# A change to a kernel

A Trainium2 kernel in raw Bass for eight cores. Each change is traced through the code before it is run; then its result is given, and at the end why.

## The inputs

From the reference program:

~~~python
D_MODEL = 1024
BATCH = 1
SEQ = 1024
DEPTH = 1
CHUNK = 64
Q_BLOCK = 128
HEAD_DIM = 64
NORM_EPS = 1e-6
DA_HEADS = 4
DA_QK_WIDTH = DA_HEADS * 2 * HEAD_DIM
DA_V_WIDTH = DA_HEADS * 2 * HEAD_DIM
SW_HEADS = 8
SW_KV_HEADS = 2
SW_WINDOW = 128
SW_PREV_CHUNKS = SW_WINDOW // CHUNK - 1
SW_Q_WIDTH = SW_HEADS * HEAD_DIM
SW_KV_WIDTH = SW_KV_HEADS * HEAD_DIM
SSM_INNER = D_MODEL
SSM_HEAD_DIM = 64
SSM_HEADS = SSM_INNER // SSM_HEAD_DIM
SSM_GROUPS = 2
SSM_STATE = 128
SSM_CONV = 4
SSM_CONV_DIM = SSM_INNER + 2 * SSM_GROUPS * SSM_STATE
MLP_HIDDEN = 4 * D_MODEL
N_BRANCHES = 3
IN_SPLITS = (DA_QK_WIDTH, DA_QK_WIDTH, DA_V_WIDTH,
             SW_Q_WIDTH, SW_KV_WIDTH, SW_KV_WIDTH,
             SSM_INNER, SSM_CONV_DIM, SSM_HEADS,
             N_BRANCHES * D_MODEL)
D_IN_PROJ = sum(IN_SPLITS)
BRANCH_WIDTHS = (DA_V_WIDTH, SW_Q_WIDTH, SSM_INNER)
BRANCH_IN = sum(BRANCH_WIDTHS)
N_ALIBI_HEADS = SW_HEADS + DA_HEADS
SW_SLOPES = ALIBI_SLOPES[:SW_HEADS]
~~~

The reference program's inputs, by name, type and shape, before any split over the cores:

~~~text
x: float32 [1, 1024, 1024]
c: float32 [1, 1024]
ada_w: float32 [1, 1024, 6144]
ada_b: float32 [1, 6144]
norm_mix_g: float32 [1, 1024]
w_in: float32 [1, 1024, 7952]
da_lambda_q1: float32 [1, 64]
da_lambda_k1: float32 [1, 64]
da_lambda_q2: float32 [1, 64]
da_lambda_k2: float32 [1, 64]
da_subln_g: float32 [1, 128]
sw_sinks: float32 [1, 8]
ssm_conv_w: float32 [1, 4, 1536]
ssm_conv_b: float32 [1, 1536]
ssm_dt_bias: float32 [1, 16]
ssm_A_log: float32 [1, 16]
ssm_D: float32 [1, 16]
ssm_norm_g: float32 [1, 1024]
w_branch: float32 [1, 2048, 1024]
w_out: float32 [1, 1024, 1024]
norm_mlp_g: float32 [1, 1024]
w_mlp1: float32 [1, 1024, 4096]
w_mlp2: float32 [1, 4096, 1024]
final_norm_g: float32 [1024]
~~~

## The kernel

This version passes the check below. Parts that the changes do not touch are left out, as marked.

~~~python
from contextlib import ExitStack
import numpy as np
import concourse.bass as bass
from concourse import mybir
F32 = mybir.dt.float32
F32R = mybir.dt.float32r
ALU = mybir.AluOpType
ACT = mybir.ActivationFunctionType
AX = mybir.AxisListType
CORES = 8
P = 128
T = 1024
D = 1024
KT = D // P
NB = T // P
OWN = T - P
HALF = 512
EPS = 1e-6
HD = 64
DA_HEADS = 4
# ... lines 21 to 25 left out
TAPS = 4
LAM_INIT = 0.8 - 0.6 * 1.0
DA_OUT = 1.0 - LAM_INIT
SCALE = HD ** -0.5
NEG = -1.0e30
CW = P + TAPS
# ... lines 32 to 52 left out
UNITS = [u for _, us in JOB_UNITS for u in us]
_at = UNITS.index("out00")
UNITS[_at:_at + 8] = [f"out{h}{2 * part + i}" for part in range(2) for h in range(2) for i in range(2)]
UNIT = {u: n for n, u in enumerate(UNITS)}
UNITS_OF = {name: [UNIT[u] for u in us] for name, us in JOB_UNITS}
LAST_UNIT = {}
for _j, _name in enumerate(JOBS):
    LAST_UNIT[_name] = max([UNIT[u] for _, us in JOB_UNITS[:_j + 1] for u in us])
N_UNITS = len(UNITS)
RAW = 4
MORE_RAW = 6
RAW_STAGES = [(0, RAW), ((UNIT["gate_a00"] + RAW) // RAW * RAW, RAW + 3)]
RAW_STAGES.append((RAW_STAGES[1][0] + 2 * RAW_STAGES[1][1], RAW + MORE_RAW))
RAW_SLOT, RAW_LOAD = [], []
for _n in range(N_UNITS):
    _from, _count = [stage for stage in RAW_STAGES if stage[0] <= _n][-1]
    RAW_SLOT.append((_n - _from) % _count)
    RAW_LOAD.append(RAW_SLOT.count(RAW_SLOT[-1]))
SPLIT = 5
WHOLE = [UNIT[u] for name, us in JOB_UNITS if name in ("branch_a0", "branch_a1") for u in us]
SPLIT_UNITS = [n for n in range(N_UNITS) if n not in WHOLE]
SPLIT_COUNT = [sum(m not in WHOLE for m in range(n + 1)) for n in range(N_UNITS)]
ADA_SUMS = [(s, h) for s in range(2, 6) for h in range(2)]
ADA_PIECES = 4
ADA_RING = 4
MIX_PIECES = 2 * KT
MIX_BUFFERS = 8
# ... lines 80 to 93 stand in the diff
_c = {True: 0, False: 0}
for _n in range(N_UNITS):
    _c[lo_on_pool(_n)] += _n not in WHOLE
    LO_COUNT.append(_c[lo_on_pool(_n)])
C_GMIX, C_GMLP, C_GSSM = 0, 8, 16
# ... lines 99 to 110 left out
K_ID, K_TRI, K_LOW, K_SUM, K_ALL = 0, P, 2 * P, 3 * P, 3 * P + HEADS
CHANNEL_TILES = 16
class Steps:
    def __init__(self, eng, sem):
        self.eng, self.sem, self.k = eng, sem, 0
    def mark(self, ins):
        ins.then_inc(self.sem, 1)
        self.k += 1
    def settle(self):
        self.eng.wait_ge(self.sem, self.k)
def build(nc, x_in, x_own_in, mix_in, ada_in, w_in, dt_in, par_in, con_in, da_tab, sw_tab, lam_in, fin_in, out):
    with ExitStack() as ctx:
        def sb(name, shape, dt=F32):
            return ctx.enter_context(nc.sbuf_tensor(name, shape, dt))
        h_hi = sb("h_hi", [P, KT, T], F32R)
        h_lo = sb("h_lo", [P, KT, T], F32R)
# ... lines 127 to 129 left out
        area = sb("area", [P, 8, T])
        ring = sb("ring", [P, ADA_RING, T])
        gates = sb("gates", [P, 3, T])
        maps = sb("maps", [P, 3, T])
# ... lines 134 to 136 left out
        bias = sb("bias", [P, T])
# ... lines 138 to 143 left out
        ones = sb("ones", [P, P])
        eps = sb("eps", [P, 1])
        dt_shift = sb("dt_shift", [P, 1])
        mod = sb("mod", [P, MODS])
        a_mix = sb("a_mix", [P, KT])
        a_mlp = sb("a_mlp", [P, KT])
# ... lines 150 to 155 left out
        mxp = sb("mxp", [P, 4])
# ... lines 157 to 159 left out
        sums = sb("sums", [P, 8])
        id_ = con[:, K_ID:K_ID + P]
# ... lines 162 to 167 left out
        dtm = maps[:, 2, :].rearrange("p (n x) -> p n x", n=8)
        ssm_state = bias
        a_tiles = bias[:, 0:HALF]
        tok, xd, btok = (2, 3), (4, 5), (6, 7)
        raw_units = [raw[:, n] for n in range(RAW)] + [area[:, 0], area[:, 1], area[:, 2], swb[:], maps[:, 0], maps[:, 1]]
        residual_rows, gate_mix_rows, gate_mlp_rows = area[:, 6, :], area[:, 7, :], ybuf[:]
# ... lines 174 to 179 stand in the diff
        st0, ms = st[:, 0:HALF], st[:, HALF:T]
        mix_columns = ms[:, 3 * P:3 * P + 2 * KT]
        mod_columns = ms[:, 2 * P:2 * P + MODS]
        rstd = tr[:]
        x1_rstd = st[:, 0:P]
        square_sums = acc[1][:].rearrange("p (c x) -> p c x", c=NB)
        squares = [maps[:, 0], maps[:, 1], xtok[:]]
        partial_sums = [maps[:, 2], gates[:, 2]]
        w_dt = ybuf[:, HALF:HALF + 2 * KT * HEADS].rearrange("p (k h) -> p k h", k=KT)
        dt_shift_sum = st[:, HALF - 1:HALF]
        mix_buffers = [swb[:], bias[:], gates[:, 0], gates[:, 1]] + [ring[:, n] for n in range(ADA_RING)]
        S = {}
        for name in """par_in id_in con_in lam_in wdt_in x_in0 x_in1 x_in2 x_in3 x_in4 x_in5 x_in6 x_in7
            mix_in0 mix_in1 mix_in2 mix_in3 mix_in4 mix_in5 mix_in6 mix_in7 raw_in0 raw_in1 raw_in2 raw_in3
            raw_in4 raw_in5 raw_in6 raw_in7 raw_in8 raw_in9
            ada_in0 ada_in1 ada_in2 ada_in3 sw_tab_in da_tab_in x_own_in fin_in out_saved
            hi_ready lo_pool lo_dve unit_done v_done turn_done acc_free0 acc_free1
            dve_own ready lam_dots lam_exps sq_ready sq_used sq_sum sq_fed root_ready root_inverted root_spread x_scaled root_loaded
# ... lines 198 to 200 left out
            csb_ready l_masked l_exp m_ready g_ready ydiag_done yoff_done y_part y_gated y_sq y_root y_ready mod_rest
# ... lines 202 to 205 left out
            x1_ready x1_sq x1_ms x1_root x1_turned x2_scaled x2_hi x2_lo rows_spread rows_taken
            hid_ready hid_turned hid_hi hid_lo f_ready f_sq f_ms f_root f_gained f_inverted f_out f_out_act""".split():
            S[name] = ctx.enter_context(nc.semaphore(name))
        x_in_s = [S[f"x_in{n}"] for n in range(KT)]
        mix_s = [S[f"mix_in{n}"] for n in range(MIX_BUFFERS)]
        raw_s = [S[f"raw_in{n}"] for n in range(RAW + MORE_RAW)]
        ada_s = [S[f"ada_in{n}"] for n in range(ADA_RING)]
# ... lines 213 to 218 stand in the diff
            return raw_units[RAW_SLOT[n]]
        def raw_loaded(n):
            return raw_s[RAW_SLOT[n]], 16 * RAW_LOAD[n]
        def lo_ready(n):
            return (S["lo_pool"] if lo_on_pool(n) else S["lo_dve"]), LO_COUNT[n]
        def job_done(name):
            if name in ("v0", "v2"):
                return S["v_done"], int(name[1]) // 2 + 1
            if UNITS_OF[name]:
                return S["unit_done"], LAST_UNIT[name] + 1
            return S["turn_done"], 1 + sum(not UNITS_OF[j] and j[0] != "v" for j in JOBS[:JOB[name]])
        def freed(name):
            return acc_free[JOB[name] % 2], JOB[name] // 2 + 1
        def result(name):
            return acc[JOB[name] % 2]
# ... lines 234 to 239 left out
        def x1_tile(ap, k):
            return ap[:, k, 3 * P:4 * P]
# ... lines 242 to 245 left out
        def _(sp):
# ... lines 247 to 250 left out
            def ada_piece(p):
                slot = p % ADA_RING
                if p < ADA_RING:
                    sp.wait_ge(S["mix_fed"], MIX_PIECES - ADA_RING + p + 1)
                elif slot == ADA_PIECES - 1:
                    sp.wait_ge(S["ada_cols"], p // ADA_PIECES)
                else:
                    sp.wait_ge(S["ada_step"], p - ADA_RING + 2)
                sp.dma_start(ring[:, slot, :], ada_in[p]).then_inc(ada_s[slot], 16)
            def x_tiles(ks):
                for k in ks:
# ... lines 262 to 271 left out
                    weights(q // 4)
                if q == 7:
                    sp.dma_start(con[:, P:K_ALL], con_in[:, P:K_ALL]).then_inc(S["con_in"], 16)
                    sp.dma_start(ybuf[:, HALF:HALF + 2 * KT * HEADS], dt_in).then_inc(S["wdt_in"], 16)
# ... lines 276 to 283 stand in the diff
                elif raw_before(n) is not None:
                    sp.wait_ge(*lo_ready(raw_before(n)))
                else:
                    sp.wait_ge(*((S["scored"], 2), (S["scored"], 4), (S["scored"], 6), (S["pv_done"], 2),
                                 (S["da_turned"], 2), (S["da_turned"], 3))[RAW_SLOT[n] - RAW])
                sp.dma_start(raw_unit(n), w_in[n]).then_inc(raw_loaded(n)[0], 16)
                if n == UNIT["z10"]:
                    sp.wait_ge(S["x_scaled"], 2 * KT)
                    sp.dma_start(maps[:, 0:2, :].rearrange("p a t -> p (a t)"), sw_tab).then_inc(S["sw_tab_in"], 16)
                for _ in range(due.get(n, 0)):
                    ada_piece(piece)
                    piece += 1
# ... lines 296 to 299 left out
        def _(pool):
            def lo(n):
                pool.wait_ge(S["hi_ready"], SPLIT_COUNT[n])
                pool.tensor_tensor(w_lo[:, split_slot(n)], raw_unit(n), w_hi[:, split_slot(n)].bitcast(F32), ALU.subtract
                                   ).then_inc(S["lo_pool"], 1)
# ... lines 305 to 308 left out
        def _(pe):
# ... lines 310 to 312 left out
            def buffer_free(name):
                if JOB[name] >= 2:
                    pe.wait_ge(*freed(JOBS[JOB[name] - 2]))
# ... lines 316 to 358 left out
            def ada_columns(n, dst):
                pe.wait_ge(S["ada_sum"], ADA_PIECES * (n + 1))
# ... lines 361 to 386 left out
            def square_round(i, src):
                for c in range(NB):
                    if c % 4 == 0:
                        pe.wait_ge(*((S["sq_used"], 3 + i) if i < 2 else (S["sq_sum"], 1 + c // 4)))
                    mm = pe.matmul(square_sums[:, c], src[:, c * P:(c + 1) * P], ones[:], start=i == 0 and c % 4 == 0,
# ... lines 392 to 398 left out
            pe.wait_ge(S["root_inverted"], 1)
            pe.wait_ge(S["id_in"], 16)
            for c in range(NB):
                mm = pe.matmul(tr[:, c * P:(c + 1) * P], rms[:, 2, c:c + 1].to_broadcast([P, P]), id_, start=True, stop=True)
                if c % 4 == 3:
# ... lines 404 to 409 stand in the diff
            def turn(i):
                pe.wait_ge(*freed(f"conv{i}"))
                if i:
                    pe.wait_ge(S["tok_ready"], i)
                for c in range(NB):
                    mm = pe.transpose(tr[:, c * P:(c + 1) * P], area[:, i % 2, c * P:(c + 1) * P], id_)
                mm.then_inc(S["turned"], 1)
            def state(i):
# ... lines 418 to 424 left out
                for c in range(NB - 1):
                    blk = slice(c * P, (c + 1) * P)
                    mm = pe.matmul(st[:, (i % 4) * P:(i % 4 + 1) * P], area[:, btok[g], blk], area[:, xd[i % 2], blk],
# ... lines 428 to 558 left out
            pe.wait_ge(*freed("swq"))
            pe.wait_ge(*freed("swkv"))
# ... lines 561 to 566 left out
            pe.wait_ge(*freed("q"))
# ... lines 568 to 584 left out
            def sw_scores(r):
                pe.wait_ge(*freed("turn_swqk"))
# ... lines 587 to 611 left out
            def da_scores(h):
                pe.wait_ge(*freed("turn_q"))
                pe.wait_ge(*freed(f"k{h}"))
# ... lines 615 to 627 left out
            def values(j):
                name, first = f"v{j}", j % 2 == 0
                units = UNITS_OF["v1" if j < 2 else "v3"]
                buffer_free(name)
                for c in range(2):
                    blk = slice((2 * j + c) * P, (2 * j + c + 1) * P)
# ... lines 634 to 651 left out
            def da_turn(h):
                pe.wait_ge(S["weighted"], h + 1)
                pe.wait_ge(S["biased"], 2 * DA_HEADS if h else 2 * DA_HEADS - 2)
# ... lines 655 to 659 left out
            def da_attend(h):
                pe.wait_ge(S["da_turned_sb"], h + 1)
                pe.wait_ge(S["biased"], 2 * DA_HEADS - 1)
                pe.wait_ge(*freed("v2"))
                pe.wait_ge(*freed("v3"))
# ... lines 665 to 670 left out
            def both(hi, lo, count):
                pe.wait_ge(S[hi], count)
                pe.wait_ge(S[lo], count)
# ... lines 674 to 677 left out
            pe.wait_ge(S["mod_rest"], 1)
# ... lines 679 to 708 left out
            pe.wait_ge(*freed("turn_y"))
# ... lines 710 to 713 left out
            pe.wait_ge(*freed("turn_sw"))
            rows_job("branch_b0", o_tile, 4)
# ... lines 716 to 718 left out
            pe.wait_ge(*freed("turn_da"))
# ... lines 720 to 730 left out
            rows_job("out0", merged_tile, 0, merged_ready, range(0, 2))
            merged_turn(1)
            rows_job("out1", merged_tile, 0, merged_ready, range(0, 2))
            rows_job("out0", merged_tile, 0, merged_ready, range(2, 4))
            rows_job("out1", merged_tile, 0, merged_ready, range(2, 4))
            def last_gate_rows(ks):
                for k in ks:
                    mm = pe.matmul(tr[:, k * P:(k + 1) * P], mod[:, 40 + k:41 + k].to_broadcast([P, P]), id_, start=True, stop=True)
                return mm
            buffer_free("turn_x1")
            for j in range(KT):
                pe.wait_ge(S["x1_ready"], j // 4 + 1)
                mm = pe.transpose(result("turn_x1")[:, j * P:(j + 1) * P], residual_rows[:, j * P:(j + 1) * P], id_)
                if j % 4 == 3:
                    mm.then_inc(S["x1_turned"], 1)
                if j == 3:
                    pe.wait_ge(S["merged_lo"], 2)
                    last_gate_rows(range(0, 5))
            pe.wait_ge(S["root_inverted"], 2)
            pe.wait_ge(S["o_clipped"], 2)
# ... lines 751 to 757 stand in the diff
                    pe.wait_ge(S["hid_hi"], j - 1)
                    pe.wait_ge(S["hid_lo"], j - 1)
                elif j == 0:
                    pe.wait_ge(S["rows_taken"], 1)
                for i in range(4):
                    at = (j % 2) * HALF + i * P
                    mm = pe.transpose(tr[:, at:at + P], ring[:, 0, at:at + P], id_)
                mm.then_inc(S["hid_turned"], 1)
            for j in range(8):
                rows_job(f"up{j}", x1_tile, 0, x1_ready if j == 0 else None)
# ... lines 768 to 777 left out
        def _(act):
            split = [0]
            def hi(n):
                act.wait_ge(*raw_loaded(n))
                if SPLIT_COUNT[n] > SPLIT:
                    act.wait_ge(S["unit_done"], SPLIT_UNITS[SPLIT_COUNT[n] - SPLIT - 1] + 1)
                act.activation(w_hi[:, split_slot(n)], raw_unit(n), ACT.Copy).then_inc(S["hi_ready"], 1)
            def hi_to(name, done=None):
                stop = LAST_UNIT[name] + 1 if done is None else UNITS_OF[name][0] + done
                while split[0] < min(stop + SPLIT - 1, N_UNITS):
                    if split[0] not in WHOLE:
                        hi(split[0])
                    split[0] += 1
            def take(name, dst, width, func):
                hi_to(name)
                act.wait_ge(*job_done(name))
                act.activation(dst, result(name)[:, 0:width], func).then_inc(freed(name)[0], 1)
            def root(dst, src, width, signal):
                act.activation(dst, src, ACT.Sqrt, bias=eps[:, 0:1], scale=1.0 / width).then_inc(signal, 1)
            act.wait_ge(S["ready"], 2)
            act.activation(sums[:, 0:1], eps[:, 0:1], ACT.Sqrt).then_inc(S["root_loaded"], 1)
            def root_of_sum(dst, second, squared, first_ready, signal):
                act.wait_ge(*squared)
                act.wait_ge(*first_ready)
                act.activation(dst, second, ACT.Sqrt, bias=sums[:, 2:3], scale=1.0 / D).then_inc(signal, 1)
# ... lines 803 to 808 left out
            def mix_taken(j):
# ... lines 810 to 812 left out
                act.activation(xtok[:, (j % 4) * 2 * P:(j % 4 + 1) * 2 * P], st[:, (j % 2) * 2 * P:(j % 2 + 1) * 2 * P], ACT.Copy
                               ).then_inc(S["mix_rows"], 1)
            def next_hi():
                hi(split[0])
                split[0] += 1
# ... lines 818 to 820 left out
            next_hi()
            def window_hi(k):
                for n in range(2):
                    half = slice(n * HALF, (n + 1) * HALF)
                    act.wait_ge(S["x_scaled"], 2 * k + n + 1)
                    act.activation(h_hi[:, k, half], area[:, k, half], ACT.Identity, bias=mod[:, k:k + 1]
                                   ).then_inc(S["h_hi_ready"], 1)
# ... lines 828 to 837 stand in the diff
            def conv_par(i, n):
                at = C_CONV + i * (TAPS + 1) + n
                return par[:, at:at + 1]
            def tap(i):
                name = f"conv{i}"
                if i:
                    hi_to(name)
# ... lines 845 to 851 left out
                act.activation(area[:, i % 2, :], result(name)[:], ACT.Identity, bias=conv_par(i, 4), scale=conv_par(i, 3)
                               ).then_inc(S["tap_done"], 1)
            def silu(i):
                act.wait_ge(S["turned"], i + 1)
                if i < GROUPS:
                    act.activation(area[:, btok[i], :], tr[:], ACT.Silu).then_inc(S["tok_ready"], 1)
                else:
# ... lines 859 to 862 left out
                    act.activation(xtok[:, j * P:(j + 1) * P], tr[:, OWN:T], ACT.Silu).then_inc(S["tok_ready"], 1)
            def own_b(g):
                act.wait_ge(*freed(f"conv{g}"))
                act.activation(b_own[:, g * P:(g + 1) * P], area[:, g, OWN:T], ACT.Silu).then_inc(S["b_own_ready"], 1)
            def save_state(g):
                act.wait_ge(S["state_done"], 4 * g + 4)
                act.activation(ssm_state[:, g * HALF:(g + 1) * HALF], st0, ACT.Copy).then_inc(S["state_saved"], 1)
# ... lines 870 to 872 left out
            act.activation(dt_shift[:], dt_shift_sum, ACT.Copy).then_inc(S["dt_shift_taken"], 1)
            act.wait_ge(S["dt_shift_taken"], 1)
            act.activation(area[:, 4, :], tr[:], ACT.Identity, bias=dt_shift[:, 0:1]).then_inc(S["dt_saved"], 1)
# ... lines 876 to 887 left out
            act.activation(dtm[:, 6, 0:HEADS], st[:, 2 * P:2 * P + HEADS], ACT.Exp).then_inc(S["cs_exps"], 1)
# ... lines 889 to 905 left out
            for g in range(GROUPS):
                act.activation(c_own[:, g * P:(g + 1) * P], result("C")[:, g * CW + TAPS:(g + 1) * CW], ACT.Identity,
                               bias=conv_par(10 + g, 4), scale=conv_par(10 + g, 3)).then_inc(S["c_tapped"], 1)
# ... lines 909 to 912 left out
            act.wait_ge(*freed("C"))
# ... lines 914 to 923 left out
            act.activation(blocks_of(swb[:, HALF + 2 * P:T]), rows[:, :, P:2 * P], ACT.Copy).then_inc(freed("swkv")[0], 1)
# ... lines 925 to 934 left out
            take("turn_swqk", swb[:, 0:HALF + 2 * P], HALF + 2 * P, ACT.Copy)
            take("k0", area[:, 0, :], T, ACT.Copy)
            decay_within(1)
            take("turn_q", qda[:], HALF, ACT.Copy)
# ... lines 939 to 941 left out
            take("k1", area[:, 1, :], T, ACT.Copy)
            gate("c", 1)
            take("k2", area[:, 2, :], T, ACT.Copy)
            gate("b", 0)
            hi_to("k3")
            act.wait_ge(S["y_gated"], 2)
            for g in range(GROUPS):
                cols = slice(g * HALF, (g + 1) * HALF)
# ... lines 950 to 956 stand in the diff
                for i in range(4):
                    s = 4 * r + i
                    p = maps[:, r, i * 2 * P:(i + 1) * 2 * P]
                    act.activation(p, p, ACT.Exp, bias=swm[:, 1, s:s + 1], scale=SCALE, accum_out=swm[:, 3, s:s + 1])
                act.activation(swm[:, 4, 4 * r:4 * r + 4], swm[:, 2, 4 * r:4 * r + 4], ACT.Exp).then_inc(S["sw_exped"], 1)
            def sw_piece(r):
                act.wait_ge(S["sw_turned"], r + 1)
                act.activation(area[:, 6 + r, :], tr[:], ACT.Copy).then_inc(S["sw_turned_sb"], 1)
            def turned_y():
                act.wait_ge(*job_done("turn_y"))
                for j in range(8):
                    act.activation(o_tile(h_hi, 8 + j), result("turn_y")[:, j * P:(j + 1) * P], ACT.Identity,
                                   scale=par[:, C_GSSM + j:C_GSSM + j + 1]).then_inc(S["o_hi_c"], 1)
            def turned_sw():
                act.wait_ge(*job_done("turn_sw"))
                act.activation(h_hi[:, 2:4, 0:2 * P], result("turn_sw")[:, 0:HALF].rearrange("p (a c) -> p a c", a=2), ACT.Copy
                               ).then_inc(S["o_hi_b"], 1)
            def da_exp(h):
                for m in range(2):
                    act.wait_ge(S["negmax"], 2 * h + m + 1)
# ... lines 977 to 990 stand in the diff
            turned_y()
            values(1)
            sw_piece(1)
            act.wait_ge(S["sw_out"], 2)
            act.activation(swb[:, 0:HALF], st0, ACT.Copy).then_inc(S["sw_copied"], 1)
# ... lines 996 to 1002 left out
            hi_to("gate_a0", 2)
            turned_map(0)
            hi_to("gate_a0")
            da_exp(3)
            hi_to("gate_a1", 2)
# ... lines 1008 to 1013 left out
            act.activation(sums[:, 0:1], eps[:, 0:1], ACT.Sqrt).then_inc(S["root_loaded"], 1)
# ... lines 1015 to 1017 left out
            act.activation(bias[:, 0:HALF], xtok[:, 0:HALF], ACT.Square).then_inc(S["o_sq"], 1)
            act.activation(bias[:, HALF:T], xtok[:, HALF:T], ACT.Square, scale=2.0 ** -30).then_inc(S["o_sq"], 1)
            hi_to("branch_c0")
            hi_to("branch_c1", 2)
            act.wait_ge(S["o_root"], 1)
            root(rms[:, 1, 0:DA_HEADS], rms[:, 0, 0:DA_HEADS], P, S["o_rooted"])
            hi_to("branch_c1")
            act.dma_start(residual_rows, x_own_in).then_inc(S["x_own_in"], 16)
            hi_to("branch_b0", 1)
            act.wait_ge(*job_done("turn_da"))
            act.activation(a_tiles, result("turn_da")[:, 0:HALF], ACT.Identity, scale=a_da[:, 0:1]
                           ).then_inc(freed("turn_da")[0], 1)
            hi_to("branch_a1")
            four = lambda ap: ap.rearrange("p (a c) -> p a c", a=4)
            for h in range(2):
                tiles, cols = slice(4 * h, 4 * h + 4), slice(h * HALF, (h + 1) * HALF)
                act.wait_ge(S["merged_turned"], h + 1)
                act.activation(h_hi[:, tiles, 2 * P:3 * P], four(tr[:, cols]), ACT.Copy).then_inc(S["merged_hi"], 1)
                if h == 0:
                    take("rows_mix", gate_mix_rows, T, ACT.Copy)
# ... lines 1038 to 1061 stand in the diff
                act.wait_ge(S["hid_turned"], j + 1)
                act.activation(h_hi[:, j, HALF:T], tr[:, (j % 2) * HALF:(j % 2 + 1) * HALF], ACT.Copy).then_inc(S["hid_hi"], 1)
            for j in range(8):
                take(f"up{j}", ring[:, 0, (j % 2) * HALF:(j % 2 + 1) * HALF], HALF, ACT.Relu)
                if j:
                    hidden_hi(j - 1)
            hi_to("down0", 4)
            hidden_hi(7)
            hi_to("down0")
            hi_to("down1")
            act.wait_ge(S["root_loaded"], 2)
            for h in range(2):
                cols = slice(h * HALF, (h + 1) * HALF)
                act.wait_ge(S["f_ready"], h + 1)
                act.activation(bias[:, cols], residual_rows[:, cols], ACT.Square, accum_out=sums[:, h:h + 1]).then_inc(S["f_sq"], 1)
            root_of_sum(sums[:, 3:4], sums[:, 1:2], (S["f_sq"], 2), (S["f_ms"], 1), S["f_root"])
            act.wait_ge(S["f_inverted"], 1)
            first = area[:, 3, 0:HALF]
            act.activation(first, first, ACT.Identity, scale=sums[:, 4:5]).then_inc(S["f_out_act"], 1)
            act.wait_ge(S["f_out_act"], 1)
            act.dma_start(out[:, 0:HALF], first).then_inc(S["out_saved"], 16)
        @block.vector
        def _(dve):
            own = Steps(dve, S["dve_own"])
            tt, stt, ts = dve.tensor_tensor, dve.scalar_tensor_tensor, dve.tensor_scalar
# ... lines 1087 to 1089 left out
            def lo(n):
                dve.wait_ge(S["hi_ready"], SPLIT_COUNT[n])
                tt(w_lo[:, split_slot(n)], raw_unit(n), w_hi[:, split_slot(n)].bitcast(F32), ALU.subtract
                   ).then_inc(S["lo_dve"], 1)
            def lo_to(name, done=None):
                stop = min((LAST_UNIT[name] + 1 if done is None else UNITS_OF[name][0] + done) + SPLIT - 1, N_UNITS)
                for n in range(split[0], stop):
                    if not lo_on_pool(n) and n not in WHOLE:
                        lo(n)
                split[0] = max(split[0], stop)
            dve.memset(ones[:], 1.0).then_inc(S["ready"], 1)
            dve.memset(eps[:], EPS).then_inc(S["ready"], 1)
            def sum_squares(out, parts, tiles, half=slice(0, T), signal="sq_used"):
                dve.wait_ge(S["sq_ready"], tiles)
                return tt(out[:, half], parts[0][:, half], parts[1][:, half], ALU.add).then_inc(S[signal], 1)
# ... lines 1105 to 1115 left out
            dve.reciprocal(rms[:, 2, :], rms[:, 1, :]).then_inc(S["root_inverted"], 1)
# ... lines 1117 to 1120 left out
            def ada_sum(piece, loaded, i, before, start=0):
                first, second = piece[:, 0:HALF], piece[:, HALF:T]
                dve.wait_ge(*loaded)
                if i == start:
                    ts(first, first, c_sb[:, 2 * i:2 * i + 1], None, ALU.mult).then_inc(S["ada_step"], 1)
                else:
                    dve.wait_ge(S["ada_sum"], summed[0])
                    stt(out=first, in0=first, scalar=c_sb[:, 2 * i:2 * i + 1], in1=before[:, HALF:T],
                        op0=ALU.mult, op1=ALU.add).then_inc(S["ada_step"], 1)
# ... lines 1130 to 1133 left out
            def ada_piece(p):
                slot = p % ADA_RING
                ada_sum(ring[:, slot], (ada_s[slot], 16 * (p // ADA_RING) + 16), p % ADA_PIECES, ring[:, (p - 1) % ADA_RING])
            piece = [0]
            def ada_after(name):
                for _ in range(ADA_AFTER[name]):
                    ada_piece(piece[0])
                    piece[0] += 1
            def mix_gain(j):
                tiles = lambda ap: ap.rearrange("p (a b) -> p a b", a=2)[:, :, j:j + 1]
                dve.wait_ge(S["mix_cols"], j + 1)
                tt(tiles(mod[:, 0:2 * KT]), tiles(mix_columns), tiles(par[:, C_ADAB:C_ADAB + 2 * KT]), ALU.add
                   ).then_inc(S["mix_taken"], 1)
                dve.wait_ge(S["mix_taken"], j + 1)
                stt(out=a_mix[:, j:j + 1], in0=mod[:, KT + j:KT + j + 1], scalar=1.0, in1=par[:, C_GMIX + j:C_GMIX + j + 1],
                    op0=ALU.add, op1=ALU.mult).then_inc(S["mix_gain"], 1)
            def x_scaled(k):
                dve.wait_ge(S["mix_gain"], k + 1)
                for n in range(2):
                    half = slice(n * HALF, (n + 1) * HALF)
                    dve.wait_ge(S["root_spread"], n + 1)
                    stt(out=area[:, k, half], in0=area[:, k, half], scalar=a_mix[:, k:k + 1], in1=rstd[:, half],
                        op0=ALU.mult, op1=ALU.mult).then_inc(S["x_scaled"], 1)
            def h_low(k):
                for n in range(2):
                    half = slice(n * HALF, (n + 1) * HALF)
                    dve.wait_ge(S["h_hi_ready"], 2 * k + n + 1)
# ... lines 1161 to 1171 stand in the diff
                return par[:, at:at + 1]
            def conv(i):
                name = f"conv{i}"
                psum, dst = result(name), area[:, i % 2, :]
                dve.wait_ge(*job_done(name))
                edge = of(psum[:, 0:OWN], P)[:, :, P - TAPS + 1:P]
                tt(edge, edge, valid[:, 0:NB - 1].unsqueeze(2).to_broadcast([P, NB - 1, TAPS - 1]), ALU.mult
                   ).then_inc(S["edge_done"], 1)
                dve.wait_ge(S["tap_done"], i + 1)
                for s in range(1, TAPS):
                    step = stt(out=dst[:, s:T], in0=psum[:, 0:T - s], scalar=conv_par(i, TAPS - 1 - s), in1=dst[:, s:T],
                               op0=ALU.mult, op1=ALU.add)
                    if s < TAPS - 1:
                        own.mark(step)
                        own.settle()
                step.then_inc(freed(name)[0], 1)
            def dt_x(j):
# ... lines 1189 to 1193 left out
                tt(heads(area[:, xd[j % 2], 0:OWN]), heads(area[:, tok[j % 2], 0:OWN]),
                   weight.unsqueeze(3).to_broadcast([P, NB - 1, 2, HD]), ALU.mult).then_inc(S["xd_ready"], 1)
# ... lines 1196 to 1200 left out
            for q in range(2):
                v = ybuf[:, 2 * q * HD:2 * (q + 1) * HD]
                dve.tensor_tensor_reduce(ybuf[:, (4 + q) * HD:(5 + q) * HD], v[:, 0:HD], v[:, HD:2 * HD], 1.0, 0.0,
                                         ALU.mult, ALU.add, lam[:, q:q + 1]).then_inc(S["lam_dots"], 1)
# ... lines 1205 to 1222 left out
            own.settle()
            own.mark(tt(s2, s_, s_, ALU.mult))
            own.settle()
            own.mark(ts(q_, s2, 1.0 / 15, None, ALU.mult))
            for odd in (13, 11, 9, 7, 5, 3):
                own.settle()
                own.mark(stt(out=q_, in0=q_, scalar=1.0 / odd, in1=s2, op0=ALU.add, op1=ALU.mult))
            own.settle()
            own.mark(stt(out=q_, in0=q_, scalar=1.0, in1=s_, op0=ALU.add, op1=ALU.mult))
            own.mark(ts(dtm[:, 3, :], dtm[:, 3, :], 0.0, None, ALU.max))
            own.settle()
            own.mark(stt(out=q_, in0=q_, scalar=2.0, in1=dtm[:, 3, :], op0=ALU.mult, op1=ALU.add))
            own.settle()
            dt_ = dtm[:, 4, :]
            own.mark(tt(heads(dt_), heads(q_), valid.unsqueeze(2).to_broadcast([P, NB, HEADS]), ALU.mult))
            own.settle()
# ... lines 1239 to 1251 stand in the diff
            conv(5)
            dt_x(2)
            ada_after("conv5")
            dt_x(3)
            conv(6)
            ada_after("conv6")
            conv(7)
            dt_x(4)
            ada_after("conv7")
            dve.wait_ge(*job_done("C"))
            c_psum = of(result("C")[:, 0:GROUPS * CW], CW)
            edge = c_psum[:, :, 0:TAPS]
            tt(edge, edge, valid[:, NB - 2:NB - 1].unsqueeze(2).to_broadcast([P, GROUPS, TAPS]), ALU.mult
               ).then_inc(S["edge_done"], 1)
            dve.wait_ge(S["c_tapped"], GROUPS)
            for s in range(1, TAPS):
                for g in range(GROUPS):
                    dst = c_own[:, g * P:(g + 1) * P]
                    step = stt(out=dst, in0=c_psum[:, g, TAPS - s:CW - s], scalar=conv_par(10 + g, TAPS - 1 - s), in1=dst,
# ... lines 1271 to 1275 left out
            step.then_inc(freed("C")[0], 1)
# ... lines 1277 to 1297 left out
            def weigh_decays(g):
                dve.wait_ge(S["l_exp"], g + 1)
                dve.wait_ge(S["g_ready"], 1)
                tt(of(area[:, 4 + g, :], P), of(area[:, 4 + g, :], P),
                   ms[:, g * P:(g + 1) * P].unsqueeze(1).to_broadcast([P, GH, P]), ALU.mult).then_inc(S["m_ready"], 1)
            def gather_y(g):
                cols = slice(g * HALF, (g + 1) * HALF)
# ... lines 1305 to 1310 left out
                tt(y, y, tr[:, cols], ALU.add).then_inc(S["y_part"], 1)
# ... lines 1312 to 1314 left out
                tt(ybuf[:, cols], ybuf[:, cols], y, ALU.mult).then_inc(S["y_gated"], 1)
# ... lines 1316 to 1335 left out
            for g in range(GROUPS):
                cols = slice(g * HALF, (g + 1) * HALF)
                ts(ybuf[:, cols], ybuf[:, cols], sums[:, 4 + g:5 + g], None, ALU.mult).then_inc(S["y_ready"], 1)
            def sw_soften(r):
# ... lines 1340 to 1342 left out
                tt(maps[:, r, :], (tr, st)[r][:], maps[:, r, :], ALU.add).then_inc(S["sw_biased"], 1)
# ... lines 1344 to 1349 left out
                tt(swm[:, 2, now], swm[:, 1, now], negsink[:, now], ALU.subtract).then_inc(S["sw_negmax"], 1)
            def sw_weigh(r):
# ... lines 1352 to 1358 left out
                tt(p, p, swm[:, 5, now].unsqueeze(2).to_broadcast([P, 4, 2 * P]), ALU.mult).then_inc(S["sw_weighted"], 1)
            lo_to("k3")
            dve.wait_ge(S["ada_cols"], len(ADA_SUMS))
            tt(mod[:, 2 * KT:MODS], mod_columns[:, 2 * KT:MODS], par[:, C_ADAB + 2 * KT:C_ADAB + MODS], ALU.add
               ).then_inc(S["mod_rest"], 1)
            dve.wait_ge(S["mod_rest"], 1)
# ... lines 1365 to 1369 left out
            def turned_y():
                for j in range(8):
                    dve.wait_ge(S["o_hi_c"], 4 * (j // 4) + 4)
                    step = stt(out=o_tile(h_lo, 8 + j), in0=result("turn_y")[:, j * P:(j + 1) * P],
                               scalar=par[:, C_GSSM + j:C_GSSM + j + 1], in1=o_tile(h_hi, 8 + j).bitcast(F32),
                               op0=ALU.mult, op1=ALU.subtract)
                step.then_inc(freed("turn_y")[0], 1)
            pairs = lambda ap: ap.rearrange("p (a c) -> p a c", a=2)
            def turned_sw():
                dve.wait_ge(S["o_hi_b"], 1)
                tt(h_lo[:, 2:4, 0:2 * P], pairs(result("turn_sw")[:, 0:HALF]), h_hi[:, 2:4, 0:2 * P].bitcast(F32), ALU.subtract
                   ).then_inc(freed("turn_sw")[0], 1)
            def da_bias(h, m):
# ... lines 1383 to 1394 stand in the diff
                if not biased:
                    da_biases(h)
                dve.wait_ge(S["exped"], 2 * h + 2)
                own.mark(dve.reciprocal(rc[:], sm[:]))
                own.settle()
                own.mark(ts(xtok[:], xtok[:], rc[:, 1:2], lam[:, 5:6], ALU.mult, ALU.mult))
                own.settle()
                stt(out=softmax_map[h], in0=softmax_map[h], scalar=rc[:, 0:1], in1=xtok[:], op0=ALU.mult, op1=ALU.add
                    ).then_inc(S["weighted"], 1)
                dve.wait_ge(S["weighted"], h + 1)
            def gated(b, h):
# ... lines 1406 to 1412 stand in the diff
                dve.wait_ge(*freed(name))
                if b != "c":
                    step = tt(merged, branch_gate["c"][:, cols] if b == "b" else merged, gate, ALU.add)
                    if b == "a":
                        step.then_inc(S["merged"], 1)
                    else:
                        own.mark(step)
                        own.settle()
            turned_y()
            lo_to("v1")
            lo_to("gate_b1")
# ... lines 1424 to 1426 left out
            lo_to("v3")
            da_weigh(2)
            lo_to("gate_a0", 1)
# ... lines 1430 to 1435 left out
            dve.wait_ge(S["pv_done"], DA_HEADS)
            ts(tight, st0, 2.0 ** 60, -2.0 ** 60, ALU.min, ALU.max).then_inc(S["o_clipped"], 1)
            ts(wide, st0, 2.0 ** 70, -2.0 ** 70, ALU.min, ALU.max).then_inc(S["o_clipped"], 1)
# ... lines 1439 to 1455 left out
            tt(s1, few, sq2, ALU.add).then_inc(S["o_root"], 1)
# ... lines 1457 to 1464 left out
            tt(of(tight, P), of(wide, P), fac.unsqueeze(2).to_broadcast([P, DA_HEADS, P]), ALU.mult).then_inc(S["o_ready"], 1)
# ... lines 1466 to 1472 left out
            for h in range(2):
                tiles, cols = slice(4 * h, 4 * h + 4), slice(h * HALF, (h + 1) * HALF)
                dve.wait_ge(S["merged_hi"], h + 1)
                tt(h_lo[:, tiles, 2 * P:3 * P], four(tr[:, cols]), h_hi[:, tiles, 2 * P:3 * P].bitcast(F32), ALU.subtract
                   ).then_inc(S["merged_lo"], 1)
                if h == 0:
                    lo_to("branch_a1")
            def residual(name, h, gate_rows, spare, signal):
                cols = slice(h * HALF, (h + 1) * HALF)
                dve.wait_ge(*job_done(name))
                tt(spare[:, cols], result(name)[:, 0:HALF], gate_rows[:, cols], ALU.mult).then_inc(freed(name)[0], 1)
                dve.wait_ge(*freed(name))
                tt(residual_rows[:, cols], residual_rows[:, cols], spare[:, cols], ALU.add).then_inc(signal, 1)
            dve.wait_ge(*freed("rows_mix"))
            dve.wait_ge(S["x_own_in"], 16)
            def first_mean(sum_, squared, signal):
                dve.wait_ge(squared, 1)
# ... lines 1490 to 1528 stand in the diff
                   ).then_inc(S["hid_lo"], 1)
            for j in range(8):
                name, cols = f"up{j}", slice((j % 2) * HALF, (j % 2 + 1) * HALF)
                lo_to(name)
                dve.wait_ge(*freed(name))
                tt(ring[:, 0, cols], ring[:, 0, cols], ring[:, 0, cols], ALU.mult).then_inc(S["hid_ready"], 1)
                if j:
                    hidden_lo(j - 1)
            lo_to("down0", 4)
            hidden_lo(7)
            dve.wait_ge(S["rows_taken"], 1)
            lo_to("down0")
            residual("down0", 0, gate_mlp_rows, maps[:, 2, :], S["f_ready"])
            lo_to("down1")
            first_mean(sums[:, 0:1], S["f_sq"], S["f_ms"])
            dve.wait_ge(S["fin_in"], 16)
            dve.wait_ge(S["f_ready"], 1)
            tt(area[:, 3, 0:HALF], residual_rows[:, 0:HALF], ring[:, 1, 0:HALF], ALU.mult).then_inc(S["f_gained"], 1)
# ... lines 1547 to 1549 left out
            dve.reciprocal(sums[:, 4:5], sums[:, 3:4]).then_inc(S["f_inverted"], 1)
# ... lines 1551 to 1561 left out
def shape_constants(core):
# ... lines 1563 to 1570 left out
    first = (CORES - 1 - core) * P
# ... lines 1572 to 1585 left out
def kernel(**inputs):
# ... lines 1587 to 1589 left out
    cols = lambda v: v.reshape(-1, P).T
# ... lines 1591 to 1642 left out
    maps = []
    for core in range(CORES):
        con, da_tab, sw_tab, valid = shape_constants(core)
# ... lines 1646 to 1662 left out
~~~

## The check

Each version is built for the chip and then run in the instruction-level simulator with its race detector on. The run must end, and the outputs must be finite and agree with the reference within bounds. A version can fail by a data race, a semaphore race, a deadlock, NaN or inf, wrong values, a read of memory that it has not written, or a refusal by the build. The simulator fills memory that was never written with NaN and refuses most reads of bytes that still belong to an earlier tile. The race detector takes semaphore waits and drains, with what follows from them, as order. Queue order serves between TensorE's matmuls and transposes, except in the row-tile case below; on another engine it does not order a compute instruction's write after an earlier compute instruction's read, whatever the distance. It also counts as data races, when nothing orders them, two engines on one PSUM bank and 32-partition quadrant, reads included; two matmuls from different row tiles of one tiling mode into one bank and quadrant; and two Pool instructions in which different Q7 cores both read or both write the same 16 partitions, the cores being counted from each operand's start partition. A wait on an engine's compute instruction covers its earlier compute instructions. Most reads of SBUF or PSUM bytes last written under another tensor's name are refused, padding included.

## Change 1, to the kernel above

~~~diff
--- before.py
+++ after.py
@@ -80,14 +80,15 @@
 MIX_GROUPS = 4
 CONV_LAG = 2
 LOOK = 2
-ADA_AFTER = {"conv3": 4, "conv4": 4, "conv5": 3, "conv6": 3, "conv7": 2, "C": 3, "conv8": 3, "conv9": 2,
+ADA_FIRST = 4
+ADA_AFTER = {"conv2": 2, "conv3": 2, "conv4": 4, "conv5": 4, "conv6": 3, "conv7": 2, "C": 3, "conv8": 2, "conv9": 2,
              "k0": 2, "gate_c0": 2, "k1": 2, "gate_c1": 2}
 MODS = 6 * KT
 DVE_UNITS = ("swkv1", "q1", "q3")
 def lo_on_pool(n):
     if n < 2 or UNITS[n] in DVE_UNITS:
         return False
-    if n >= UNIT["branch_c00"]:
+    if n >= UNIT["gate_a00"]:
         return False
     return n < UNIT["gate_c00"] or n % 3 == 0
 LO_COUNT = []
@@ -174,6 +175,7 @@
         softmax_map = [ring[:, 0], maps[:, 0], maps[:, 1], maps[:, 2]]
         branch_gate = {"c": gates[:, 0], "b": gates[:, 1], "a": gates[:, 2]}
         maps_turned = [ybuf, swb, bias, xtok]
+        bias_tables = [bias[:], ring[:, 1], bias[:], ring[:, 1]]
         acc = [ctx.enter_context(nc.psum_tensor(f"acc{i}", [P, T], F32)) for i in range(2)]
         tr = ctx.enter_context(nc.psum_tensor("tr", [P, T], F32))
         st = ctx.enter_context(nc.psum_tensor("st", [P, T], F32))
@@ -213,6 +215,8 @@
         acc_free = [S["acc_free0"], S["acc_free1"]]
         def raw_before(n):
             return next((m for m in range(n - 1, -1, -1) if RAW_SLOT[m] == RAW_SLOT[n]), None)
+        def bias_loaded(h):
+            return (ada_s[1], 16 * (len(ADA_SUMS) * ADA_PIECES // ADA_RING + h // 2 + 1)) if h % 2 else (S["da_tab_in"], 16 * (h // 2) + 16)
         def split_slot(n):
             return (SPLIT_COUNT[n] - 1) % SPLIT
         def raw_unit(n):
@@ -276,8 +280,10 @@
             weights(2)
             weights(3)
             sp.dma_start(ybuf[:, 0:4 * HD], lam_in).then_inc(S["lam_in"], 16)
-            piece = 0
-            due = {LAST_UNIT[name] + RAW + SPLIT - 1: count for name, count in ADA_AFTER.items()}
+            for piece in range(ADA_FIRST):
+                ada_piece(piece)
+            piece = ADA_FIRST
+            due = {LAST_UNIT[name] + RAW + SPLIT - 1: count for name, count in ADA_AFTER.items() if name not in ("conv2", "conv3")}
             for n in range(RAW, N_UNITS):
                 if raw_before(n) in WHOLE:
                     sp.wait_ge(S["unit_done"], raw_before(n) + 1)
@@ -404,6 +410,9 @@
                     mm.then_inc(S["root_spread"], 1)
             mix_turn(0)
             mix_rows(1)
+            buffer_free("conv1")
+            pe.matmul(result("conv1")[:, 0:HALF].rearrange("p (a c) -> p a c", c=P), id_, ones[:].unsqueeze(1).to_broadcast([P, 4, P]),
+                      start=True, stop=True)
             mix_turn(1)
             def window_ready(k):
                 pe.wait_ge(S["h_low"], 2 * k + 2)
@@ -751,7 +760,7 @@
             pe.matmul(x1_rstd, sums[:, 5:6].to_broadcast([P, P]), id_, start=True, stop=True).then_inc(S["root_spread"], 1)
             last_gate_rows(range(5, KT)).then_inc(S["rows_spread"], 1)
             def x1_ready(k):
-                pe.wait_ge(S["x2_lo"], k // 2 + 1)
+                pe.wait_ge(S["x2_lo"], k + 1)
             def hidden_turn(j):
                 pe.wait_ge(S["hid_ready"], j + 1)
                 if j >= 2:
@@ -828,10 +837,9 @@
             window_hi(0)
             mix_taken(1)
             window_hi(1)
+            next_hi()
             for k in range(2, KT):
                 mix_taken(k)
-                if k == 2:
-                    next_hi()
                 window_hi(k)
             next_hi()
             next_hi()
@@ -950,7 +958,7 @@
                 act.activation(area[:, 6, cols], ybuf[:, cols], ACT.Square, accum_out=sums[:, g:g + 1]).then_inc(S["y_sq"], 1)
             act.wait_ge(S["y_sq"], GROUPS)
             root(sums[:, 2:4], sums[:, 0:2], HALF, S["y_root"])
-            act.dma_start(bias[:], da_tab[0]).then_inc(S["da_tab_in"], 16)
+            act.dma_start(bias_tables[0], da_tab[0]).then_inc(bias_loaded(0)[0], 16)
             take("k3", area[:, 3, :], T, ACT.Copy)
             def sw_exp(r):
                 act.wait_ge(S["sw_negmax"], r + 1)
@@ -977,14 +985,16 @@
                     p = softmax_map[h] if m == 0 else xtok[:]
                     col = 2 * (h % 2) + m
                     act.activation(p, p, ACT.Exp, bias=mx[:, col:col + 1], accum_out=sm[:, m:m + 1]).then_inc(S["exped"], 1)
-                if h + 1 < DA_HEADS:
-                    act.dma_start(bias[:], da_tab[h + 1]).then_inc(S["da_tab_in"], 16)
+                if h + 2 < DA_HEADS:
+                    act.dma_start(bias_tables[h + 2], da_tab[h + 2]).then_inc(bias_loaded(h + 2)[0], 16)
             def values(j):
                 take(f"v{j}", area[:, 4 + j, :], T, ACT.Copy)
             def turned_map(h):
                 act.wait_ge(S["da_turned"], h + 1)
                 act.activation(maps_turned[h][:], tr[:], ACT.Copy).then_inc(S["da_turned_sb"], 1)
             sw_exp(0)
+            act.wait_ge(S["mod_rest"], 1)
+            act.dma_start(bias_tables[1], da_tab[1]).then_inc(bias_loaded(1)[0], 16)
             sw_exp(1)
             values(0)
             sw_piece(0)
@@ -1038,24 +1048,33 @@
                     hi_to("out0", 1)
             act.wait_ge(S["merged"], 2)
             act.dma_start(ring[:, 1, :], fin_in).then_inc(S["fin_in"], 16)
-            for h in range(2):
+            def x1_square(h):
                 cols = slice(h * HALF, (h + 1) * HALF)
-                hi_to("out0", 6 + h)
                 act.wait_ge(S["x1_ready"], h + 1)
                 act.activation(bias[:, cols], residual_rows[:, cols], ACT.Square, accum_out=sums[:, 6 + h:7 + h]).then_inc(S["x1_sq"], 1)
+            def x1_scaled(ks):
+                for k in ks:
+                    blk = slice(k * P, (k + 1) * P)
+                    step = act.activation(area[:, 5, blk], result("turn_x1")[:, blk], ACT.Copy, scale=a_mlp[:, k:k + 1])
+                return step
+            hi_to("out0", 6)
+            x1_square(0)
+            act.wait_ge(S["x1_turned"], 1)
+            x1_scaled(range(0, 4)).then_inc(S["x1_turned"], 1)
+            x1_square(1)
             root_of_sum(sums[:, 3:4], sums[:, 7:8], (S["x1_sq"], 2), (S["x1_ms"], 1), S["x1_root"])
-            act.wait_ge(S["x1_turned"], 2)
-            for k in range(4, KT):
-                blk = slice(k * P, (k + 1) * P)
-                step = act.activation(area[:, 5, blk], result("turn_x1")[:, blk], ACT.Copy, scale=a_mlp[:, k:k + 1])
-            step.then_inc(freed("turn_x1")[0], 1)
+            act.wait_ge(S["x1_turned"], 3)
+            x1_scaled(range(4, 6))
             for k in range(KT):
+                if k == 2:
+                    x1_scaled(range(6, KT)).then_inc(freed("turn_x1")[0], 1)
                 if k == 4:
+                    hi_to("out0", 7)
+                if k == 6:
                     hi_to("out1")
-                act.wait_ge(S["x2_scaled"], k // 2 + 1)
-                step = act.activation(x1_tile(h_hi, k), area[:, 5, k * P:(k + 1) * P], ACT.Identity, bias=mod[:, 24 + k:25 + k])
-                if k % 2:
-                    step.then_inc(S["x2_hi"], 1)
+                act.wait_ge(S["x2_scaled"], (1, 2, 3, 3, 4, 4, 5, 5)[k])
+                act.activation(x1_tile(h_hi, k), area[:, 5, k * P:(k + 1) * P], ACT.Identity, bias=mod[:, 24 + k:25 + k]
+                               ).then_inc(S["x2_hi"], 1)
             act.wait_ge(S["rows_spread"], 1)
             act.activation(gate_mlp_rows, tr[:], ACT.Copy).then_inc(S["rows_taken"], 1)
             def hidden_hi(j):
@@ -1161,11 +1180,13 @@
                     stt(out=h_lo[:, k, half], in0=area[:, k, half], scalar=mod[:, k:k + 1], in1=h_hi[:, k, half].bitcast(F32),
                         op0=ALU.add, op1=ALU.subtract).then_inc(S["h_low"], 1)
             for k in range(KT):
+                if k == 0:
+                    lo(0)
                 mix_gain(k)
                 x_scaled(k)
-                if k in (0, CONV_LAG):
-                    lo(k // CONV_LAG)
                 h_low(k)
+                if k == CONV_LAG - 1:
+                    lo(1)
             split[0] = 2
             def conv_par(i, n):
                 at = C_CONV + i * (TAPS + 1) + n
@@ -1239,13 +1260,14 @@
             stt(out=heads(dtm[:, 0, :]), in0=heads(dt_), scalar=-1.0, in1=exp_a[:].unsqueeze(1).to_broadcast([P, NB, HEADS]),
                 op0=ALU.mult, op1=ALU.mult).then_inc(S["dt_ready"], 1)
             conv(2)
+            ada_after("conv2")
             conv(3)
+            ada_after("conv3")
             dve.wait_ge(S["cs_exps"], 1)
             own.mark(tt(dtm[:, 5, 0:last], dtm[:, 5, 0:last], dtm[:, 4, 0:last], ALU.mult))
             ts(dtm[:, 6, HEADS:2 * HEADS], st[:, 2 * P:2 * P + HEADS], -1.0, None, ALU.mult).then_inc(S["decay_ready"], 1)
             own.settle()
             dt_x(0)
-            ada_after("conv3")
             conv(4)
             dt_x(1)
             ada_after("conv4")
@@ -1383,12 +1405,12 @@
                 col = 2 * (h % 2) + m
                 p = softmax_map[h] if m == 0 else xtok[:]
                 dve.wait_ge(S["scored"], 2 * h + m + 1)
-                dve.tensor_tensor_reduce(p, (st, tr)[m][:], bias[:], SCALE, NEG, ALU.add, ALU.max, mxp[:, col:col + 1]
+                dve.tensor_tensor_reduce(p, (st, tr)[m][:], bias_tables[h], SCALE, NEG, ALU.add, ALU.max, mxp[:, col:col + 1]
                                          ).then_inc(S["biased"], 1)
                 dve.wait_ge(S["biased"], 2 * h + m + 1)
                 ts(mx[:, col:col + 1], mxp[:, col:col + 1], -1.0, None, ALU.mult).then_inc(S["negmax"], 1)
             def da_biases(h):
-                dve.wait_ge(S["da_tab_in"], 16 * h + 16)
+                dve.wait_ge(*bias_loaded(h))
                 da_bias(h, 0)
                 da_bias(h, 1)
             def da_weigh(h, biased=False):
@@ -1406,7 +1428,7 @@
                 name, cols = f"branch_{b}{h}", slice(h * HALF, (h + 1) * HALF)
                 gate = branch_gate[b][:, cols]
                 merged = area[:, 3, cols]
-                if b != "c":
+                if b != "c" and name != "branch_b0":
                     lo_to(name, len(UNITS_OF[name]) - 1)
                 dve.wait_ge(*job_done(name))
                 tt(gate, result(name)[:, 0:HALF], gate, ALU.mult).then_inc(freed(name)[0], 1)
@@ -1490,39 +1512,37 @@
                 ts(sums[:, 2:3], sum_, 1.0 / D, EPS, ALU.mult, ALU.add).then_inc(signal, 1)
             lo_to("out0", 5)
             residual("out0", 0, gate_mix_rows, maps[:, 2, :], S["x1_ready"])
+            residual("out1", 1, gate_mix_rows, maps[:, 2, :], S["x1_ready"])
+            first_mean(sums[:, 6:7], S["x1_sq"], S["x1_ms"])
             lo_to("out0", 6)
-            first_mean(sums[:, 6:7], S["x1_sq"], S["x1_ms"])
-            residual("out1", 1, gate_mix_rows, maps[:, 2, :], S["x1_ready"])
-            dve.wait_ge(S["x1_turned"], 1)
-            for k in range(4):
-                blk = slice(k * P, (k + 1) * P)
-                step = ts(area[:, 5, blk], result("turn_x1")[:, blk], a_mlp[:, k:k + 1], None, ALU.mult)
-            own.mark(step)
             dve.wait_ge(S["x1_root"], 1)
             dve.reciprocal(sums[:, 5:6], sums[:, 3:4]).then_inc(S["root_inverted"], 1)
-            def x2_scaled(n):
-                if n < 2:
-                    own.settle()
-                else:
-                    dve.wait_ge(*freed("turn_x1"))
-                dve.wait_ge(S["root_spread"], 3)
-                cols = area[:, 5, n * 2 * P:(n + 1) * 2 * P]
-                tt(pairs(cols), pairs(cols), x1_rstd.unsqueeze(1).to_broadcast([P, 2, P]), ALU.mult).then_inc(S["x2_scaled"], 1)
-            def x2_lo(n):
-                dve.wait_ge(S["x2_hi"], n + 1)
-                for k in (2 * n, 2 * n + 1):
-                    step = stt(out=x1_tile(h_lo, k), in0=area[:, 5, k * P:(k + 1) * P], scalar=mod[:, 24 + k:25 + k],
-                               in1=x1_tile(h_hi, k).bitcast(F32), op0=ALU.add, op1=ALU.subtract)
-                step.then_inc(S["x2_lo"], 1)
-            x2_scaled(0)
-            x2_scaled(1)
+            dve.wait_ge(S["x1_turned"], 3)
+            def x2_scaled(first, count):
+                cols = area[:, 5, first * P:(first + count) * P]
+                tt(cols.rearrange("p (a c) -> p a c", c=P), cols.rearrange("p (a c) -> p a c", c=P),
+                   x1_rstd.unsqueeze(1).to_broadcast([P, count, P]), ALU.mult).then_inc(S["x2_scaled"], 1)
+            def x2_lo(k):
+                dve.wait_ge(S["x2_hi"], k + 1)
+                stt(out=x1_tile(h_lo, k), in0=area[:, 5, k * P:(k + 1) * P], scalar=mod[:, 24 + k:25 + k],
+                    in1=x1_tile(h_hi, k).bitcast(F32), op0=ALU.add, op1=ALU.subtract).then_inc(S["x2_lo"], 1)
+            dve.wait_ge(S["root_spread"], 3)
+            x2_scaled(0, 1)
+            x2_scaled(1, 1)
             x2_lo(0)
-            x2_scaled(2)
             x2_lo(1)
-            x2_scaled(3)
-            lo_to("out1")
+            x2_scaled(2, 2)
             x2_lo(2)
             x2_lo(3)
+            dve.wait_ge(*freed("turn_x1"))
+            x2_scaled(4, 2)
+            lo_to("out0", 7)
+            x2_lo(4)
+            x2_lo(5)
+            x2_scaled(6, 2)
+            lo_to("out1")
+            x2_lo(6)
+            x2_lo(7)
             def hidden_lo(j):
                 dve.wait_ge(S["hid_hi"], j + 1)
                 tt(h_lo[:, j, HALF:T], tr[:, (j % 2) * HALF:(j % 2 + 1) * HALF], h_hi[:, j, HALF:T].bitcast(F32), ALU.subtract
~~~

### Trace

**Step 1, the hunks in order.**
- Constants: `ADA_FIRST = 4`; `ADA_AFTER` gains `conv2` and is redistributed; `lo_on_pool` stops at `gate_a00`.
- `bias_tables` alternates `bias` and `ring[:, 1]`; `bias_loaded` alternates `da_tab_in` and `ada_in1`.
- SP issues ada pieces 0..3 ahead of the unit loop.
- PE: a dummy matmul into `result("conv1")[:, 0:HALF]`; `x1_ready` counts `x2_lo` per tile.
- ACT: `next_hi` moved; da_tab DMAs prefetch two heads ahead; the x1 tail scales all eight tiles, raises `x1_turned` itself, and raises `x2_hi` per tile.
- DVE: `lo(0)`/`lo(1)` moved; ada calls moved; da table names changed; one `lo_to` removed in `gated`; x1 tail rewritten.

**Step 2, ada counts.** The new values are 2+2+4+4+3+2+3+2+2 = 24, plus 8 = 32, which equals 8 sums × 4 pieces. SP issues 4 first, and `due` omits conv2 and conv3 (also 4). DVE's running totals are 2, 4, 8, 12, 15, 17, 20, 22, 24, none behind the old 4, 8, 11, 14, 16, 19, 22, 24 at the same job. Pieces 0..3 wait for `mix_fed` 13..16. Mix pieces 12..15 occupy `mix_buffers[4..7]`, the four ring slots, so each slot has been read before it is overwritten. Weights 0..3 and `lam_in` are issued before these waits.

**Step 3, can SP stall on ada?** Piece 11 now waits for `ada_cols` 2 at conv5's due unit instead of conv6's, and piece 19 for `ada_cols` 4 at C's instead of conv8's. DVE finishes pieces 4..7 after conv4 and 12..15 after conv7, so the sums exist. SP issues a job's pieces only at `LAST_UNIT + 8`, leaving PE further loaded units. The PE lines that call `ada_columns` are left out; this remains a small open risk.

**Step 4, the start.** DVE's `lo(0)` now precedes `mix_gain(0)` and waits for `hi_ready` 1. ACT's first `next_hi()` stands before `window_hi(0)`, so it needs no `x_scaled`. `lo(1)` follows `h_low(1)` and waits for `hi_ready` 2; ACT issues it after `window_hi(1)`, which needs only `x_scaled` 4, made at k = 1. No cycle.

**Step 5, the dummy matmul.** Does it hit `square_sums` in `acc[1]`? PE has already passed `pe.wait_ge(S["root_inverted"], 1)`; the reciprocal follows the root of those sums, so their reading is over. `id_in` was waited for, and `ones` was an operand of the square rounds. Output and moving operand are [128, 4, 128], 512 fp32, one bank. Conv1's own opening matmul, if marked as start, clears the bits for that bank, per the Trainium skill's PSUM page; the conv lines are left out.

**Step 6, bias tables.** Slot 1 receives pieces 1, 5, ..., 29: eight loads, 128. `bias_loaded(1)` is 16·(8+0+1) = 144 and `bias_loaded(3)` is 160. On `da_tab_in`, heads 0 and 2 give 16 and 32. ACT issues table 1 after `mod_rest`, which DVE raises after `ada_cols` 8. That covers every ada read and makes all SP increments of `ada_in1` earlier than ACT's, so no mixed count arises. In `da_exp(h)`, waits on `negmax` 2h+1 and 2h+2 follow DVE's reads of table h, so the load of h+2 into the same buffer is ordered. `turned_map(2)` writes `bias` after `da_turned` 3, and PE's da_turn waits for `biased` 8. `fin_in` enters `ring[:, 1]` after `merged` 2, beyond `negmax` 8.

**Step 7, does ACT's wait on `mod_rest` block?** DVE needs `lo_to("k3")` and PE's columns first. ACT ran `hi_to("k3")` and took k3 earlier, so nothing visible requires ACT beyond that point.

**Step 8, Pool units moved to DVE, and the dropped `lo_to`.** Counts, SP's `lo_ready` and DVE's loop all derive from `lo_on_pool`, so they stay consistent. `lo_to("gate_a0", 1)` reaches first+5, past one gate half if that has four units. For `branch_b0`, any full `lo_to("branch_c1")` reaches four units further. Whether it stands earlier on DVE is in lines left out.

**Step 9, `x1_turned`.** PE gives two increments and ACT one. ACT's wait for 1 comes before its own increment, so PE's first is the only one that can meet it. Waits for 3 require all three. No remaining printed wait uses 2.

**Step 10, x1 values and banks.** ACT reads tiles 0..3 (first bank) while PE writes tiles 4..7 (second bank). Tiles 4..7 are read after 3. ACT raises `freed("turn_x1")` after tiles 6, 7. DVE's scaling of tiles 0..3 waits for `x1_turned` 3, that of 4..7 for `freed`, which also covers the unmarked tiles 4, 5. `root_spread` 3 covers `x1_rstd`. `a_mlp` reaches ACT through `x1_ready` 1.

**Step 11, x1 waits by hand.** DVE raises `x2_scaled` as (0), (1), (2,3), (4,5), (6,7): 1..5. ACT waits 1, 2, 3, 3, 4, 4, 5, 5. DVE does x2_lo(0) and (1) after `x2_hi` 1 and 2, which need only 2. At k = 2 ACT frees the bank before waiting for 3; DVE raises 3, then 4. `lo_to("out0", 7)` needs ACT's hi at k = 4, issued before ACT's wait for 4. `lo_to("out1")` needs hi at k = 6, issued before the wait for 5, and k = 5 needs only 4. The last tile raises `x2_lo` 8, as `x1_ready(7)` asks.

**Step 12, means.** `residual("out1")` now precedes `first_mean`. `lo_to("out0", 5)` reaches first+9, beyond all eight out units, so out1 can finish. ACT's square 0 needs `x1_ready` 1, square 1 needs 2; `x1_ms` follows. No circle.

**Step 13, weighing.** No fault was found in the printed lines. The riskiest new access is the table load into `ring[:, 1]`, closed by `act.wait_ge(S["mod_rest"], 1)`. The remaining doubt is a stall in left-out PE and DVE lines (Steps 3 and 8). A pass is expected.

Verdict before the run: it passes the check (chance of passing: 77 in 100).

### Result

The version passed the check. It also gave the right result on a Trainium2 chip.

## Why change 1 passed

A near version failed with a semaphore race:

~~~text
SemaphoreRace: DVE (I-4928) waits for semaphore $136 da_tab_in >= 16, which can be met by Activation (I-3882) (incremented it to 16) and also by Activation (I-3892) (incremented it to 32): on hardware the wait may pass after either.
~~~

From that version to this one (the hunks that bear on the fault; 3 others are left out):

~~~diff
--- before.py
+++ after.py
@@ -216,4 +216,6 @@
         def raw_before(n):
             return next((m for m in range(n - 1, -1, -1) if RAW_SLOT[m] == RAW_SLOT[n]), None)
+        def bias_loaded(h):
+            return (ada_s[1], 16 * (len(ADA_SUMS) * ADA_PIECES // ADA_RING + h // 2 + 1)) if h % 2 else (S["da_tab_in"], 16 * (h // 2) + 16)
         def split_slot(n):
             return (SPLIT_COUNT[n] - 1) % SPLIT
@@ -957,5 +959,5 @@
             act.wait_ge(S["y_sq"], GROUPS)
             root(sums[:, 2:4], sums[:, 0:2], HALF, S["y_root"])
-            act.dma_start(bias_tables[0], da_tab[0]).then_inc(S["da_tab_in"], 16)
+            act.dma_start(bias_tables[0], da_tab[0]).then_inc(bias_loaded(0)[0], 16)
             take("k3", area[:, 3, :], T, ACT.Copy)
             def sw_exp(r):
@@ -985,5 +987,5 @@
                     act.activation(p, p, ACT.Exp, bias=mx[:, col:col + 1], accum_out=sm[:, m:m + 1]).then_inc(S["exped"], 1)
                 if h + 2 < DA_HEADS:
-                    act.dma_start(bias_tables[h + 2], da_tab[h + 2]).then_inc(S["da_tab_in"], 16)
+                    act.dma_start(bias_tables[h + 2], da_tab[h + 2]).then_inc(bias_loaded(h + 2)[0], 16)
             def values(j):
                 take(f"v{j}", area[:, 4 + j, :], T, ACT.Copy)
@@ -993,5 +995,5 @@
             sw_exp(0)
             act.wait_ge(S["mod_rest"], 1)
-            act.dma_start(bias_tables[1], da_tab[1]).then_inc(S["da_tab_in"], 16)
+            act.dma_start(bias_tables[1], da_tab[1]).then_inc(bias_loaded(1)[0], 16)
             sw_exp(1)
             values(0)
@@ -1407,5 +1411,5 @@
                 ts(mx[:, col:col + 1], mxp[:, col:col + 1], -1.0, None, ALU.mult).then_inc(S["negmax"], 1)
             def da_biases(h):
-                dve.wait_ge(S["da_tab_in"], 16 * h + 16)
+                dve.wait_ge(*bias_loaded(h))
                 da_bias(h, 0)
                 da_bias(h, 1)
~~~

The easiest place to break was the prefetch of two bias tables. ACT issues table 0, then table 1 after `mod_rest`, and no wait on DVE's use of table 0 lies between them. `bias_loaded` keeps it right: even heads count on `da_tab_in` (16, 32), odd heads on `ada_in1` (144, 160).

Each later increment comes after the earlier wait. Table 2 is issued after `negmax` 2, which DVE raises after its `da_tab_in` wait for 16. Table 3 follows `negmax` 4, after the wait for 144. Table 1 follows `mod_rest`, hence `ada_cols` 8 and DVE's last wait for 128 on `ada_in1`.

The near version put every table on `da_tab_in`. The message names DVE's wait for 16 and two Activation increments, to 16 and 32; in ACT's program order these are tables 0 and 1, since the load of `da_tab[0]` and the load of `da_tab[1]` after `mod_rest` are the first two on that semaphore. The rule is in the message, and the Trainium skill's DMA page agrees: with two DMAs in flight on one semaphore, the second's early engine completions can fill the count for the first. The kernel before the change also used one semaphore, but there `da_tab[h + 1]` was issued only after `negmax` of head h, so one table was in flight at a time.

The trace in hindsight. Step 6 decided it: 128, 144 and 160 recount correctly, and it shows that SP's increments on `ada_in1` come before ACT's. It is incomplete. It gives 16 and 32 on `da_tab_in` and uses `negmax` only to order the buffer, without saying that this also puts table 2's increment after DVE's wait for 16, or that tables 0 and 1 in flight together need two semaphores if DVE is to wait for table 0 alone. Steps 3 and 8 left open stalls in left-out PE and DVE lines, and Step 5 left open conv1's opening matmul; the passing run and the correct chip result show that none of these broke this version.

To carry over. When a DMA prefetch goes from one load in flight to two, check that no wait's count can be met by a load that it does not count: a separate semaphore per in-flight buffer, and each later load on that semaphore ordered after the earlier wait or after the increments which that wait counted.
